# A change to a kernel

A Trainium2 kernel in raw Bass. Each change is traced through the code before it is run; then its result is given, and at the end why.

## The inputs

From the reference program:

~~~python
D_MODEL = 1024
BATCH = 1
SEQ = 512
DEPTH = 2
GRID_W = 64
CTX_LEN = 256
Q_BLOCK = 128
EPS = 1e-6
ROPE_BASE = 10000.0
H_A = 8
Q_LORA = 384
KV_LORA = 256
NOPE_A = 64
ROPE_A = 32
V_A = 64
H_B = 4
DH_B = 64
V_B = 2 * DH_B
D_FF = 2816
CONV_W = 3
QKV_B = H_B * 2 * DH_B
IN_W = Q_LORA + KV_LORA + ROPE_A + 3 * QKV_B + 2 * D_MODEL
N_EVEN = (DEPTH + 1) // 2
N_ODD = DEPTH // 2
POOL_WINDOWS = (2, 4, 8, 16)
POOL_GROUPS = 4
POOL_WIDTH = D_MODEL // 2
POOL_GDIM = POOL_WIDTH // POOL_GROUPS
SGU_GROUPS = 4
SGU_WIDTH = D_MODEL // 2
SGU_GDIM = SGU_WIDTH // SGU_GROUPS
SGU_CHUNK = 128
EVEN_IN = POOL_WIDTH + 2 * SGU_WIDTH
EVEN_MIX = POOL_WIDTH + SGU_WIDTH
NSA_HEADS = 8
NSA_KV_GROUPS = 2
NSA_HPG = NSA_HEADS // NSA_KV_GROUPS
NSA_HEAD_DIM = 64
NSA_WIDTH = NSA_HEADS * NSA_HEAD_DIM
NSA_KV_WIDTH = NSA_KV_GROUPS * NSA_HEAD_DIM
CMP_BLOCK = 32
CMP_STRIDE = 16
CMP_HIDDEN = 128
SEL_BLOCK = 64
SEL_TOPK = 16
WINDOW = 512
FORCE_SCORE = 1.0e4
ROPE_THETA = 500000.0
def setup_inputs(seed=0):
    out = dict(first_inputs(seed))
    for name, value in second_inputs(seed + 1).items():
        if name != "x":
            out[name + "_2"] = value
    return out
def setup_inputs(seed=0):
    import zlib
    import numpy as np
    out = dict(_drawn_inputs(seed))
    spreads = {}
    factors = {'g_mix': 8.0,
     'g_ffn': 3.745,
     'g_q': 8.0,
     'g_kv': 8.0,
     'lam_q1': 7.201,
     'lam_k1': 8.0,
     'lam_q2': 6.692,
     'lam_k2': 7.873,
     'g_sub': 8.0,
     'conv_b': 8.0,
     'ev_sgu_ln_b_2': 6.504,
     'od_cmp_k_pos_2': 8.0}
    for name, (base, spread) in spreads.items():
        noise = np.random.default_rng([zlib.crc32(name.encode()), seed]).standard_normal(out[name].shape)
        drawn = base * np.exp(spread * noise) if base else spread * noise
        out[name] = __import__('jax').numpy.asarray(drawn.astype(out[name].dtype))
    for name, factor in factors.items():
        out[name] = (out[name] * factor).astype(out[name].dtype)
    return out
~~~

## The kernel

This version passes the check below. Parts that the changes do not touch are left out, as marked.

~~~python
import itertools
import math
from contextlib import ExitStack
import numpy as np
from concourse import mybir
P = 128
D = 1024
DC = D // P
N_LAT, N_CTX = 512, 256
N_TOK = N_LAT + N_CTX
CTX, LAT = (0, N_CTX), (N_CTX, N_TOK)
DEPTH = 2
# ... lines 13 to 24 left out
Z_GB = Z_GA + D
# ... lines 26 to 28 left out
TT = T2 // P
# ... lines 30 to 33 left out
NSA_ROPE, NSA_THETA = NSA_D // 4, 500000.0
RET_H, RET_D, RET_THETA = 4, 128, 10000.0
O_Q = 0
O_KC, O_VC, O_KS, O_VS, O_KW, O_VW = (512 + 128 * i for i in range(6))
O_GT = 512 + 768
O_RQ = O_GT + 3 * NSA_H
# ... lines 40 to 46 stand in the diff
F32 = mybir.dt.float32
I32 = mybir.dt.int32
F32R = mybir.dt.float32r
SLOT = 2048
N_SLOTS = 2
HALF_FC = FC // 2
# ... lines 53 to 56 left out
def blocks_of(name):
    def step(start, end, width):
        return [[(a, min(a + width, end))] for a in range(start, end, width)]
    if name == "w_ada":
        return step(0, 6 * D, 256)
    if name == "w_in":
# ... lines 63 to 66 left out
        return blocks + [[(Z_GA + a, Z_GA + a + P), (Z_GB + a, Z_GB + a + P)] for a in range(0, D, P)]
# ... lines 68 to 96 left out
    nk, at, out = ROWS[name] // P, 0, []
    for _ in range(LAYERS[name]):
# ... lines 99 to 108 left out
    at, out = 0, {}
# ... lines 110 to 113 left out
C1, NV1 = columns(VEC1)
# ... lines 115 to 123 left out
        self.sem, self.name, self.step, self.count, self.at = sem, name, step, 0, {}
# ... lines 125 to 128 left out
        self.at[key] = self.count
# ... lines 130 to 133 left out
    def wait_ge(self, signal, *key):
        if signal.known is None:
            return
        self.wait_count(signal.sem, signal.name, signal.known[key] * signal.step)
# ... lines 138 to 143 left out
        self.name, self.views, self.signals = name, views, signals
# ... lines 145 to 147 left out
    def take(self, queue, *key, place=None):
        i = self.n % len(self.views) if place is None else place
        self.n += place is None
        assert key not in self.where, (self.name, key)
        if self.held[i] is not None and self.given_back is not None:
            name, event = self.given_back[self.held[i]]
            queue.wait_ge(self.signals[name], *event)
        self.held[i] = key
        self.where[key] = i
        return self.views[i]
    def at(self, *key):
        return self.views[self.known[key] if self.known else 0]
    def back(self, key, signal, *event):
        self.given[key] = signal.name, event
        return signal(*event)
    def also(self, key, signal, *event):
        self.given[key] = signal.name, event
class Turns:
    def __init__(self, items):
        self.items, self.n = items, 0
    def next(self):
        self.n += 1
        return self.items[(self.n - 1) % len(self.items)]
class Layout:
    def __init__(self, arena, start, end):
        self.arena, self.at, self.end = arena, start, end
# ... lines 174 to 202 left out
        for half in range(2):
# ... lines 204 to 209 left out
        for half in range(2):
# ... lines 211 to 229 left out
def head_items(layer, engine):
# ... lines 231 to 233 left out
    first = {i: x for x, (i, c) in enumerate(slots) if c == 0}
# ... lines 235 to 256 left out
    start, at = [], 0
# ... lines 258 to 268 left out
        lo = scored.get(2 * per_head * (n - 1) - 1, -1) + 1 if n > 1 else 0
        hi = scored[2 * per_head * n] - 1
        for i, step in enumerate(steps):
            plan[lo + i * (hi - lo) // len(steps)]["pieces"].append(step)
    gates = [[] for _ in slots]
# ... lines 274 to 296 left out
        out.extend((what, y) for at, y in ob.get(what, ()) if at == x)
# ... lines 298 to 330 left out
def build(nc, dram, out, book):
    with ExitStack() as ctx:
# ... lines 333 to 335 left out
        ws = ctx.enter_context(nc.sbuf_tensor("split_weights", [P, N_SLOTS * 2 * SLOT], F32R))
        ws = ws[:, :].rearrange("p (i s n) -> p i s n", i=N_SLOTS, s=2)
# ... lines 338 to 353 left out
            s = Signal(ctx.enter_context(nc.semaphore(name)), name, book, step)
            signals[name] = s
            return s
        def buffers(name, views):
            b = Buffers(name, views, book, signals)
            rings.append(b)
# ... lines 360 to 366 stand in the diff
            errands.append(what)
        product = signal("product")
        turned = signal("turned")
        copied = signal("copied")
        squared = signal("squared")
        logged = signal("logged")
        rooted = signal("rooted")
        h_hi = signal("h_hi")
# ... lines 375 to 381 left out
        h_lo = signal("h_lo")
        halves_sum = signal("halves_sum")
        w_lo = signal("w_lo")
        scaled = signal("scaled")
# ... lines 386 to 392 left out
        dotted = signal("ada_dotted")
        modded = signal("modded")
# ... lines 395 to 405 left out
        c_in, ident_in, wide_in, vec_in, lam_in, const_in = (
            load(n) for n in ("c", "ident", "wide", "vec", "lam", "const"))
        small_in = load("vec2")
        first_in = [load(f"first_{b}") for b in range(8)]
        x_in = {(c, s): load(f"x_{c}_{s[0]}") for s in (LAT, CTX) for c in (0, 4)}
# ... lines 411 to 419 left out
        raw = [common(SLOT) for _ in range(N_SLOTS)]
        ident, ones = common(P), common(P)
        stats = common(n_stat, 6)
        silu_c = common(DC, 2)
        eps_col, both_gain, both_eps = common(1), common(DC), common(1)
        wide_at = common.at
        wide = common(2, D)
# ... lines 427 to 429 left out
        rstd = rstd_all.rearrange("p (a b) -> p a b", a=2)
        vec2 = common(DEPTH, NV2)
        vecx = common(NV2X)
        vec = common(DEPTH, NV1)
# ... lines 434 to 436 left out
        X = lay(DC, N_TOK)
# ... lines 438 to 440 left out
        mods = [lay(6 * DC, 2) for _ in range(2)]
        gain = lay(2, DC, 2)
        lam_s = lay(DEPTH, 5)
        gsub_s = lay(DEPTH)
        region = lay.at
        assert region <= hid_at
        def h_part(k, a, b):
            return HS[:, 0, k, a:b], HS[:, 1, k, a:b]
# ... lines 449 to 453 left out
        def vc(l, name, j=0):
            return vec[:, l, C1[name][0] + j:C1[name][0] + j + 1]
        def mod(l, g, c, s):
            return mods[l][:, g * DC + c, s:s + 1]
# ... lines 458 to 481 left out
        def act_prepare():
# ... lines 483 to 488 left out
            if i >= N_SLOTS and book:
                act.wait_ge(product, *book["ended"][blocks[i - N_SLOTS]])
            act.wait_ge(raw_in[raw_slot(key)], *key)
            act.e.activation(ws[:, i % N_SLOTS, 0, 0:nk * w], raw_view(key), ACT.Copy).then_inc(*w_hi(*key))
        def dve_prepare():
# ... lines 494 to 499 left out
            i = block_no[key] % N_SLOTS
            dve.wait_ge(w_hi, *key)
            dve.e.tensor_tensor(ws[:, i, 1, 0:nk * w], raw_view(key), ws[:, i, 0, 0:nk * w].bitcast(F32),
                                ALU.subtract).then_inc(*w_lo(*key))
# ... lines 504 to 512 left out
        def mm(dst, pairs):
            n = len(pairs)
            for i, (a, b) in enumerate(pairs):
                ins = pe.e.matmul(dst, a, b, start=i == 0, stop=i == n - 1)
            return ins
        def mm3(dst, pairs, gates=()):
            n = len(pairs)
            for i, (a, b) in enumerate(pairs):
                if gates:
                    pe.wait_ge(*gates[i])
                pe.e.matmul(dst, a[0], b[0], start=i == 0, stop=False)
# ... lines 524 to 532 stand in the diff
                    a, b = pairs[k]
                    pe.e.matmul(dst, a[0], b[0], start=k == 0, stop=False)
                    pe.e.matmul(dst, a[0], b[1], start=False, stop=False)
                    last.append(pe.e.matmul(dst, a[1], b[0], start=False, stop=k == n - 1))
            return last
        ROOTS, SILU, SIGMOID, GELU = ("natural_log_exp_and_others", "silu_and_others", "sigmoid_and_others",
# ... lines 539 to 541 left out
        def act_square(site, s, c, view, **more):
            row = rows.take(act, site, s, c)[:, 0:view.shape[-1]]
            act.e.activation(row, view, ACT.Square, **more).then_inc(*squared(site, s, c))
        def pe_square(site, s, c, n, w, which):
            pe.wait_ge(squared, site, s, c)
            if c == 0:
                banks.take(pe, site, s, place=6 + which)
            ps = banks.views[6 + which]
            pe.e.matmul(ps[:, 0:w], ones, rows.at(site, s, c)[:, 0:w], start=c == 0, stop=c == n - 1).then_inc(
                *rows.back((site, s, c), product, "square", site, s, c))
        def act_square_summed(site, s, c, n, w, which, view, **more):
            if c == 0:
                act.e.activation(rstd[:, which, 0:w], view, ACT.Square, **more).then_inc(*squared(site, s, c))
            else:
                act_square(site, s, c, view, **more)
        def pool_square_summed(site, s, c, n, w, which):
            if 0 < c < n - 1:
                acc = rstd[:, which, 0:w]
# ... lines 560 to 562 left out
                pool.e.tensor_tensor(acc, acc, rows.at(site, s, c)[:, 0:w], ALU.add).then_inc(
                    *rows.back((site, s, c), pooled, site, s, c))
        def pe_square_summed(site, s, n, w, which):
            pe.wait_ge(pooled, site, s, n - 2)
            pe.wait_ge(squared, site, s, n - 1)
            ps = banks.take(pe, site, s, place=6 + which)
            pe.e.matmul(ps[:, 0:w], ones, rstd[:, which, 0:w], start=True, stop=False)
            pe.e.matmul(ps[:, 0:w], ones, rows.at(site, s, n - 1)[:, 0:w], start=False, stop=True).then_inc(
                *rows.back((site, s, n - 1), product, "square", site, s, n - 1))
        def act_log(site, s, n, w, which, width):
            act.wait_ge(product, "square", site, s, n - 1)
            act.e.activation(rstd[:, which, 0:w], banks.at(site, s)[:, 0:w], ACT.Ln, bias=eps_col,
                             scale=1.0 / width).then_inc(*banks.back((site, s), logged, site, s))
        def act_root(site, s, w, which):
            act.wait_ge(logged, site, s)
            act.e.activation(rstd[:, which, 0:w], rstd[:, which, 0:w], ACT.Exp, scale=-0.5).then_inc(*rooted(site, s))
        scratch = Layout(arena, region, arena_n)
        first_w = [scratch(SLOT) for _ in range(8)]
        junk = scratch(D)
# ... lines 582 to 584 left out
        lam_inits = [0.8 - 0.6 * math.exp(-0.3 * l) for l in range(DEPTH)]
        STREAMS = (LAT, CTX)
        def tokens_of(l):
            return slice(LAT[0] if l == DEPTH - 1 else 0, N_TOK)
        def mine(l):
            return STREAMS[:1] if l == DEPTH - 1 else STREAMS
# ... lines 591 to 660 stand in the diff
                        if before:
                            dve.wait_ge(dotted, *before)
                        before = ("first", b, j, s)
                        dve.e.tensor_tensor_reduce(
                            junk, first_w[b][:, j * D:(j + 1) * D], wide[:, s, :], 1.0, 0.0, ALU.mult, ALU.add,
                            mods[0][:, 2 * b + j, s:s + 1]).then_inc(*dotted(*before))
            dve.wait_ge(lam_in, "k")
# ... lines 668 to 687 stand in the diff
                    v = mods[l][:, g * DC:(g + 1) * DC, s]
                    a = C1["b_ada"][0] + g * DC
                    dve.e.tensor_tensor(v, v, vec[:, l, a:a + DC], ALU.add).then_inc(*modded("bias", l, g, s))
        def dve_gain(l, which, g, gname, streams):
            a = C1[gname][0]
            for s in range(streams):
                dve.wait_ge(modded, "bias", l, g, s)
                dve.e.scalar_tensor_tensor(
                    out=gain[:, which, :, s], in0=mods[l][:, g * DC:(g + 1) * DC, s], scalar=1.0,
                    in1=vec[:, l, a:a + DC], op0=ALU.add, op1=ALU.mult).then_inc(*modded("gain", l, which, s))
        mod_y = {which: buffers(f"mod_{which}", v) for which, v in
# ... lines 699 to 727 stand in the diff
        head_lay = Layout(arena, half_n0, arena_n)
        CQ = head_lay(2, Q_LORA // P, N_TOK, words=split_words)
        CKV = head_lay(2, KV_LORA // P, N_TOK, words=split_words)
        QH, KH = (head_lay(2, 2, N_TOK, words=split_words) for _ in range(2))
        wide_rows = Layout(arena, head_lay.at, arena_n)
        PR = head_lay(3, N_TOK)
        PT = [head_lay(2, 4 * P, words=split_words) for _ in range(2)]
        spare = Layout(arena, wide_at, wide_at + 2 * D)
# ... lines 736 to 739 left out
        KT = wide_rows(N_LAT)
# ... lines 741 to 751 left out
        GS = x_lay(4, N_LAT)
        kr, kr2 = slice(NOPE_A, NOPE_A + ROPE_A), slice(NOPE_A + ROPE_A, P)
        LATENTS = (("cq", CQF, CQ, ((0, 0, 2), (1, 2, 1)), "g_q"), ("ckv", CKVF, CKV, ((2, 0, 2),), "g_kv"))
        def latent_streams(l, name):
            return mine(l) if name == "cq" else STREAMS
        def pe_latents(l):
            for name, dst, _, parts, _ in LATENTS:
                n = dst.shape[1]
                squares = []
                for blk, m0, mn in parts:
                    w = pe_block("w_in", l, blk)
                    side = [(l, name, m, LAT) for m in range(mn)] if blk == 0 else []
# ... lines 764 to 772 stand in the diff
                                ps = banks.take(pe, "latent", l, name, m0 + m, s, place=turn6.next())
                                mm3(ps[:, 0:s[1] - s[0]], [(w(k, m * P, (m + 1) * P), h_part(k, *s)) for k in range(DC)],
                                    h_gates(l, 0, s)).then_inc(*product("latent", l, name, m0 + m, s))
                            if len(squares) >= len(latent_streams(l, name)):
                                pe_square(*squares.pop(0))
                            squares.append(((name, l), s, m0 + m, n, s[1] - s[0], i))
                    pe_ends(("w_in", l, blk), "latent", l, name, m0 + mn - 1, latent_streams(l, name)[-1])
                for q in squares:
                    pe_square(*q)
            w = pe_block("w_in", l, 3)
            for s in STREAMS:
                ps = banks.take(pe, "kr", l, s, place=turn6.next())
                mm3(ps[:, 0:s[1] - s[0]], [(w(k, 0, P), h_part(k, *s)) for k in range(DC)]).then_inc(*product("kr", l, s))
            pe_ends(("w_in", l, 3), "kr", l, CTX)
        def act_latents(l):
            for name, dst, split, parts, _ in LATENTS:
                n = dst.shape[1]
                for blk, m0, mn in parts:
                    act_prepare()
                    for m in range(m0, m0 + mn):
                        for s in latent_streams(l, name):
                            act.wait_ge(product, "latent", l, name, m, s)
                            act.e.activation(dst[:, m, s[0]:s[1]], banks.at("latent", l, name, m, s)[:, 0:s[1] - s[0]],
                                             ACT.Copy).then_inc(
                                *banks.back(("latent", l, name, m, s), copied, name, l, m, s))
                            act.wait_ge(copied, name, l, m, s)
                            act_square((name, l), s, m, dst[:, m, s[0]:s[1]])
                for i, s in enumerate(latent_streams(l, name)):
                    act.wait_ge(*((h_lo, l, 0, CTX, DC - 1) if name == "cq" else (normed, "cq", l, 2, mine(l)[-1])))
# ... lines 802 to 811 left out
            act.wait_ge(product, "kr", l, CTX)
            act.e.activation(KRF[kr, CTX[0]:CTX[1]], banks.at("kr", l, CTX)[kr, 0:N_CTX], ACT.Copy,
                             scale=kc("scale_a")[kr, :]).then_inc(*banks.back(("kr", l, CTX), copied, "kr", l, CTX))
            act.wait_ge(roped, l, "kr")
            act.wait_ge(copied, "kr", l, CTX)
# ... lines 817 to 820 left out
            act.wait_ge(const_in)
            act.e.activation(rot_r, kc("rot_b"), ACT.Copy).then_inc(*w_half("rot_b", l))
        a_scale = float(np.float32((NOPE_A + ROPE_A) ** -0.5))
        def dve_latents(l):
            for name, dst, split, parts, gname in LATENTS:
# ... lines 826 to 828 left out
                for i, s in enumerate(latent_streams(l, name)):
                    dve.wait_ge(rooted, (name, l), s)
# ... lines 831 to 834 left out
                for s in latent_streams(l, name):
                    for m in range(n):
                        hi, lo = (split[:, j, m, s[0]:s[1]] for j in range(2))
                        dve.wait_ge(w_half, name, l, m, s)
                        dve.e.tensor_tensor(lo, dst[:, m, s[0]:s[1]], hi.bitcast(F32), ALU.subtract).then_inc(
# ... lines 840 to 849 left out
            dve.e.tensor_tensor(KRF[kr, lat], KRF[kr, lat], KT[kr, :], ALU.add).then_inc(*roped(l, "kr"))
            for b in range(2):
                for at in (kr, kr2):
                    dve.wait_ge(w_half, "kr", l, b, kr.start)
                    dve.e.scalar_tensor_tensor(out=KH[at, b, 1, :], in0=KRF[kr, :], scalar=1.0 / a_scale,
                                               in1=KH[kr, b, 0, :].bitcast(F32), op0=ALU.mult, op1=ALU.subtract).then_inc(
# ... lines 856 to 890 left out
        def pe_gate(l, m, s, g, w, place):
            n = s[1] - s[0]
            ps = banks.take(pe, "gate", l, m, s, g, place=place)
            mm3(ps[:, 0:n], [(w(k, g * P, (g + 1) * P), h_part(k, *s)) for k in range(DC)]).then_inc(
                *product("gate", l, m, s, g))
            pe_ends(("w_in", l, 6 + H_B + m), "gate", l, m, s, g)
        def pe_heads(l):
# ... lines 898 to 907 left out
            for item in head_items(l, "pe"):
# ... lines 909 to 931 left out
                elif what == "v_b":
# ... lines 933 to 936 left out
                    mm3(ps[:, 0:256], [(h_part(k, t * P, (t + 1) * P), w_v(k, 0, 256)) for k in range(DC)]).then_inc(
                        *product("v_b", l, b, t))
                    pe_ends(("w_in", l, 4 + b), "v_b", l, b, t)
                elif what == "b_qk":
# ... lines 941 to 944 left out
                    mm3(ps[:, 0:s[1] - s[0]], [(w_qk(k, g * P, (g + 1) * P), h_part(k, *s)) for k in range(DC)]).then_inc(
# ... lines 946 to 1006 left out
                elif what == "values":
# ... lines 1008 to 1019 left out
                    for x in range(2):
                        hi, lo = (pt[:, s, 256 * x:256 * x + 256] for s in range(2))
                        first, stop, kt = c == 0 and x == 0, last and x == 1, 2 * c + x
# ... lines 1023 to 1051 left out
        def act_heads(l):
# ... lines 1053 to 1055 left out
            for item in head_items(l, "act"):
# ... lines 1057 to 1158 left out
                elif what == "ob_root":
                    n, = at
                    for s in mine(l):
                        act.wait_ge(product, "ob", l, n, s)
                        act.e.activation(SQ_B[:, n % 2, s[0]:s[1]], banks.at("ob", l, n, s)[:, 0:s[1] - s[0]], ACT.Ln,
                                         bias=eps_col, scale=1.0 / P).then_inc(*banks.back(("ob", l, n, s), logged, "ob", l, n, s))
# ... lines 1165 to 1524 left out
        def pe_ffn(l):
            for half in range(2):
                for m in range(HALF_FC):
                    w = pe_block("w_up", l, half * HALF_FC + m)
                    side = [(l, half, m, LAT, g) for g in range(2)] if (half, m) == (0, 0) else []
                    dst_of = [banks.take(pe, "up", *key, place=turn6.next()) for key in side]
# ... lines 1531 to 1642 left out
        def act_roots(site, l):
            for i, s in enumerate(mine(l)):
                act_log((site, l), s, DC, s[1] - s[0], i, D)
            for i, s in enumerate(mine(l)):
                act_root((site, l), s, s[1] - s[0], i)
# ... lines 1648 to 1678 left out
        ALL = (0, T2)
# ... lines 1680 to 1776 left out
        def pe_side(keys, w, gates, x=None):
            dst_of = [banks.take(pe, *key, place=turn6.next()) for key in keys]
# ... lines 1779 to 1782 left out
        def pe_tokens_side(key, w, width, gates):
            dst_of = [banks.take(pe, *key, tt, place=turn6.next()) for tt in range(TT)]
# ... lines 1785 to 1796 left out
        def pe_out_linear(name, site):
            gates = [(h_lo, site, ALL, k) for k in range(DC)]
# ... lines 1799 to 2187 left out
        def pe_odd_keys(site):
            gates = pre_gates(site)
# ... lines 2190 to 2465 left out
        def nsa_order(engine):
            first = {u: n for n, (u, c) in enumerate(chunk_list) if c == 0}
# ... lines 2468 to 2562 left out
        def act_nsa():
            act_tables(ROOTS)
            for what, *at in nsa_order("act"):
# ... lines 2566 to 2577 left out
                elif what == "scores":
# ... lines 2579 to 2584 left out
                    for br in range(2):
                        act.e.activation(nsa_row(i, br), banks.at("nsa_s", i, br)[:, 0:nsa_row(i, br).shape[-1]], ACT.Exp,
                                         bias=st[:, br:br + 1], accum_out=st[:, 2 + br:3 + br]).then_inc(
# ... lines 2588 to 2725 left out
        def pe_retention():
            outs = []
            for what, h in RET_ORDER:
# ... lines 2729 to 2750 left out
                elif what == "mean":
                    ps = banks.take(pe, "ret_mean", h, place=turn6.next())
                    pe.wait_ge(copied, "ret_o", h)
# ... lines 2754 to 2759 left out
                elif what == "out":
# ... lines 2761 to 2764 left out
                    pe.wait_ge(h_lo, "od_y", ALL, k)
# ... lines 2766 to 2774 left out
        def act_retention():
            act_tables(SILU)
            for what, h in RET_ORDER:
                x = h % 2
                r = rstd[:, x, :]
                if what == "g":
# ... lines 2781 to 2783 left out
                    act.e.activation(RG[:, h, :], RG[:, h, :], ACT.Silu).then_inc(*copied("ret_g", h))
# ... lines 2785 to 2793 left out
                elif what == "log":
# ... lines 2795 to 2798 left out
                    act.e.activation(r, banks.at("ret_var", h), ACT.Ln, bias=eps5, scale=1.0 / P).then_inc(
                        *banks.back(("ret_var", h), logged, "ret", h))
                elif what == "root":
                    act.wait_ge(logged, "ret", h)
                    act.e.activation(r, r, ACT.Exp, scale=-0.5).then_inc(*rooted("ret", h))
                elif what == "split":
# ... lines 2805 to 2807 left out
                    act.e.activation(h2_part(k, *ALL)[0], OY[:, k, :], ACT.Copy).then_inc(*h_hi("od_y", ALL, k))
        def dve_retention():
            dve.wait_ge(dec_in)
            for what, h in RET_ORDER:
# ... lines 2812 to 2828 left out
                elif what == "mean":
                    dve.wait_ge(product, "ret_mean", h)
                    dve.e.scalar_tensor_tensor(out=RO[x], in0=banks.at("ret_mean", h), scalar=-1.0 / P, in1=RO[x],
                                               op0=ALU.mult, op1=ALU.add).then_inc(
                        *banks.back(("ret_mean", h), conv, "ret", h))
                elif what == "root":
                    dve.wait_ge(rooted, "ret", h)
# ... lines 2836 to 2838 left out
                    dve.wait_ge(copied, "ret_g", h)
                    dve.e.tensor_tensor(OY[:, 4 + h, :], r, RG[:, h, :], ALU.mult).then_inc(*normed("ret", h))
                elif what == "split":
                    hi, lo = h2_part(h, *ALL)
                    dve.wait_ge(h_hi, "od_y", ALL, h)
                    dve.e.tensor_tensor(lo, OY[:, h, :], hi.bitcast(F32), ALU.subtract).then_inc(*h_lo("od_y", ALL, h))
# ... lines 2845 to 2851 left out
        def sp_errand(what, *rest):
            if what == "raw":
# ... lines 2854 to 2857 left out
                if n >= N_SLOTS:
                    raw_free_waits(freed[n - N_SLOTS])
                slot = slots[key] = n if n < N_SLOTS else slots[freed[n - N_SLOTS]]
                _, nk, w = block_shape(*key)
                sp.e.dma_start(raw[slot][:, 0:nk * w], flat(*key)).then_inc(*raw_in[slot](*key))
# ... lines 2863 to 2874 left out
            elif what == "store_gate":
                l, m, s, g = rest
                j = gate_no(l, m, s, g)
                sp.wait_ge(copied, "gate", l, m, s, g)
                sp.e.dma_start(g_store[EARLY.index(m), :, g, s[0]:s[1]], GS[:, j % 4, 0:s[1] - s[0]]).then_inc(
                    *gate_out[j % 4](l, j))
            elif what == "load_gate":
# ... lines 2882 to 2891 left out
                sp.e.dma_start(PG[:, x:x + 2, 0:s[1] - s[0]], g_store[EARLY.index(m), :, :, s[0]:s[1]]).then_inc(
                    *gate_in[i % 2](l, m, s))
            elif what == "store_wide":
                sp.wait_ge(activated, "wide")
                sp.e.dma_start(wide_store, wide.rearrange("p a b -> p (a b)")).then_inc(*wide_out())
            elif what == "load_wide":
# ... lines 2898 to 2900 left out
                sp.e.dma_start(wide.rearrange("p a b -> p (a b)"), wide_store).then_inc(*wide_back(l))
            elif what == "ada":
                i, (l, b, j), last = rest
                if last:
                    sp.wait_ge(dotted, *last[0:3], last[3] - 1)
# ... lines 2906 to 2909 left out
                sp.e.dma_start(ADA[i], flat("w_ada", l, b)[:, j * D:(j + 1) * D]).then_inc(*ada_in[i](l, b, j))
            elif what == "load_o":
                l, k = rest
                first = sum(p["kind"] == "A" for p in pairs_of(mine(l)))
                for i in range(2):
                    sp.wait_ge(o_out[i], l, first - 2 + (first + i) % 2)
# ... lines 2916 to 2919 left out
            elif what == "store_x":
                sp.wait_ge(conv, "down", 0, 1, DC - 1, CTX)
                sp.e.dma_start(x_store.rearrange("p (c t) -> p c t", c=DC), X[:, :, LAT[0]:LAT[1]]).then_inc(*x_out())
            elif what == "load_x":
                l, = rest
                for s in mine(l):
                    sp.wait_ge(h_lo, ("merged", l), s, DC - 1)
                for s in mine(l):
                    for c in (0, 4):
                        src = dram["x_t"].rearrange("(c p) t -> p c t", p=P)[:, c:c + 4, s[0]:s[1]] if l == 0 else \
                            x_store.rearrange("p (c t) -> p c t", c=DC)[:, c:c + 4, :]
                        sp.e.dma_start(X[:, c:c + 4, s[0]:s[1]], src).then_inc(*x_back[c, s](l))
            elif what == "even":
                sp_even()
            elif what == "positions":
                sp.wait_ge(product, "ev_w_out", DC - 1)
                sp.e.dma_start(posf.bitcast(I32), dram["positions"]).then_inc(*pos_in())
            elif what == "odd":
                sp.wait_ge(h_lo, "mix_1", DC - 1)
                for kv in range(2):
                    sp.e.dma_start(W1[kv].rearrange("p j n -> p (j n)"), flat("cmp_w1", kv, 0)).then_inc(*cmp_in[kv]())
            elif what == "cmp_w2":
                sp.wait_ge(product, "square", "mix_1", ALL, DC - 1)
                sp.e.dma_start(W2, dram["cmp_w2"].rearrange("a p n -> p a n")).then_inc(*w2_in())
            elif what == "decay":
                sp.wait_ge(product, "nsa_o", len(NSA_PAIRS) - 1)
                sp.e.dma_start(DEC, dram["decay"].rearrange("p (h t) -> p h t", h=RET_H)).then_inc(*dec_in())
# ... lines 2947 to 2952 left out
        wide_store = nc.dram_tensor("wide_store", (P, 2 * D), F32).ap()
        x_store = nc.dram_tensor("x_store", (P, DC * N_LAT), F32).ap()
        def site_of(l):
            return ("x0", 0) if l == 0 else ("x2", 0)
        def vector_program():
            dve_setup()
# ... lines 2959 to 2967 stand in the diff
                dve_out(l)
                dve_modulate(l, 1, 3, ("x1", l))
                dve_ffn(l)
                if l == 0:
                    errand("store_x")
            errand("even")
            dve_both()
            for l in range(DEPTH):
# ... lines 2976 to 2985 left out
        def tensor_program():
            pe_setup()
            for l in range(DEPTH):
                pe_latents(l)
                pe_heads(l)
                pe_merge(l)
                pe_out(l)
                pe_ffn(l)
            for l in range(DEPTH):
                (pe_even, pe_odd)[l](f"mix_{l}")
                pe_out_linear(("ev_w_out", "od_w_out")[l], ("ev_y", "od_y")[l])
# ... lines 2997 to 3005 stand in the diff
                act_out(l)
                act_modulate(l, 1, 3)
                act_ffn(l)
                if l < DEPTH - 1:
                    act_roots("x2", l)
            act_last(1)
            for l in range(DEPTH):
# ... lines 3013 to 3020 left out
        def pool_program():
            pool_setup()
            for l in range(DEPTH):
# ... lines 3024 to 3027 left out
            for l in range(DEPTH):
# ... lines 3029 to 3037 left out
        def sync_program():
# ... lines 3039 to 3041 left out
            sp.wait_ge(added, ("ffn", DEPTH - 1), DC - 1)
# ... lines 3043 to 3086 left out
        a, _ = cols[name]
# ... lines 3088 to 3110 left out
    half = NSA_ROPE // 2
# ... lines 3112 to 3193 left out
def kernel(**inputs):
# ... lines 3195 to 3198 left out
    for _ in range(2):
        nc = bacc.Bacc("TRN2", target_bir_lowering=False, num_devices=1,
                       dynamic_dma_scratch_size=64)
        dram = {n: nc.dram_tensor(n + "_dram", a.shape, mybir.dt.from_np(a.dtype), kind="ExternalInput").ap()
# ... lines 3203 to 3207 left out
~~~

## The check

Each version is built for the chip and then run in the instruction-level simulator with its race detector on. The run must end, and the outputs must be finite and agree with the reference within bounds. A version can fail by a data race, a semaphore race, a deadlock, NaN or inf, wrong values, a read of memory that it has not written, or a refusal by the build. The simulator fills memory that was never written with NaN and refuses most reads of bytes that still belong to an earlier tile.

## Change 1, to the kernel above

~~~diff
--- before.py
+++ after.py
@@ -40,7 +40,8 @@
 O_RK, O_RV, O_RG = O_RQ + 512, O_RQ + 1024, O_RQ + 1536
 assert SEL_TOPK >= T2 // SEL_BLOCK and WINDOW >= T2
 MASKED = -1.0e30
-ADA_ON_PE = (0, 2, 4)
+ADA_ON_PE = (0, 4, 5, 3, 7)
+ADA_ON_DVE = (1, 2, 6)
 ALU = mybir.AluOpType
 ACT = mybir.ActivationFunctionType
 AX = mybir.AxisListType
@@ -360,7 +361,7 @@
             return b
         pe, act, dve, pool, sp = (Queue() for _ in range(5))
         banks = buffers("bank", [psum[:, b * BANK:(b + 1) * BANK] for b in range(8)])
-        turn6 = Turns(list(range(6)))
+        turn6 = Turns([3, 4, 5, 0, 1, 2])
         gen = Turns([4, 5, 7])
         errands = []
         def errand(*what):
@@ -524,9 +525,11 @@
                 pe.e.matmul(dst, a[0], b[1], start=False, stop=False)
                 ins = pe.e.matmul(dst, a[1], b[0], start=False, stop=i == n - 1)
             return ins
-        def mm3_side(products, gates):
+        def mm3_side(products, gates, behind=None):
             n = len(gates)
             for k in range(n):
+                if behind and k:
+                    behind(k - 1)
                 pe.wait_ge(*gates[k])
                 last = []
                 for dst, pairs in products:
@@ -591,70 +594,107 @@
         def sp_setup():
             sp.e.dma_start(silu_c, dram["c_pair"].rearrange("(c p) t -> p c t", p=P)).then_inc(*c_in())
             sp.e.dma_start(ident, dram["ident"]).then_inc(*ident_in())
-            for b in range(8):
+            def ada(b):
                 at, nk, w = block_shape("w_ada", 0, b)
                 sp.e.dma_start(first_w[b], dram["w_ada"][at:at + P * nk * w].rearrange("(p n) -> p n", p=P)).then_inc(
                     *first_in[b]())
-                if b == 0:
-                    sp.e.dma_start(wide, dram["c_wide"]).then_inc(*wide_in())
-                if b == 5:
-                    x_src = dram["x_t"].rearrange("(c p) t -> p c t", p=P)
-                    for s in STREAMS:
-                        for c in (0, 4):
-                            sp.e.dma_start(X[:, c:c + 4, s[0]:s[1]], x_src[:, c:c + 4, s[0]:s[1]]).then_inc(
-                                *x_in[c, s]())
+            def x(s):
+                for c in (0, 4):
+                    sp.e.dma_start(X[:, c:c + 4, s[0]:s[1]], dram["x_t"].rearrange("(c p) t -> p c t", p=P)[
+                        :, c:c + 4, s[0]:s[1]]).then_inc(*x_in[c, s]())
+            ada(0)
+            sp.e.dma_start(wide, dram["c_wide"]).then_inc(*wide_in())
+            for b in (1, 4, 2, 5, 6):
+                ada(b)
+            x(LAT)
             sp.e.dma_start(vec, dram["vec1"].rearrange("l p n -> p l n")).then_inc(*vec_in())
             sp.e.dma_start(lam_q, dram["lam"][:, 0].rearrange("l p a n -> p l a n")).then_inc(*lam_in("q"))
             sp.e.dma_start(lam_k, dram["lam"][:, 1].rearrange("l p a n -> p l a n")).then_inc(*lam_in("k"))
+            sp_errand("raw")
+            ada(3)
+            ada(7)
+            x(CTX)
             sp.e.dma_start(const, dram["const1"]).then_inc(*const_in())
             sp.e.dma_start(vec2, dram["vec2"].rearrange("l p n -> p l n")).then_inc(*small_in("vec2"))
             sp.e.dma_start(vecx, dram["vec2x"]).then_inc(*small_in("vecx"))
+            sp_errand("raw")
         def pool_setup():
             pool.e.memset(ones, 1.0).then_inc(*filled("ones"))
             pool.e.memset(eps_col, EPS).then_inc(*filled("eps"))
+        def ada_row(b):
+            return first_w[b][0:2, 0:2 * P]
+        def pe_ada(b):
+            w = first_w[b].rearrange("p (k n) -> p k n", k=DC)
+            ps = banks.take(pe, "ada", b, place=ADA_ON_PE.index(b) % 3)
+            pe.wait_ge(first_in[b])
+            mm(ps[0:2, 0:2 * P], [(silu_c[:, k, :], w[:, k, :]) for k in range(DC)]).then_inc(*product("ada", b))
+        def pe_ada_turn(b):
+            ps = banks.views[ADA_ON_PE.index(b) % 3]
+            pe.wait_ge(copied, "ada_row", b)
+            for j in range(2):
+                ins = pe.e.transpose(ps[:, 2 * (P + j):2 * (P + j) + 2], ada_row(b)[:, j * P:(j + 1) * P], ident[0:2, 0:2])
+            ins.then_inc(*turned("ada", b))
+        def act_ada(b):
+            act.wait_ge(product, "ada", b)
+            act.e.activation(ada_row(b), banks.at("ada", b)[0:2, 0:2 * P], ACT.Copy).then_inc(*copied("ada_row", b))
+            act.wait_ge(turned, "ada", b)
+            act.e.activation(mods[0][:, 2 * b:2 * b + 2, :],
+                             banks.at("ada", b)[:, 2 * P:2 * P + 4].rearrange("p (a b) -> p a b", b=2), ACT.Copy).then_inc(
+                *banks.back(("ada", b), copied, "ada", b))
         def pe_setup():
             pe.wait_ge(activated, "silu_c")
             pe.wait_ge(filled, "ones")
             pe.wait_ge(ident_in)
-            for b in ADA_ON_PE:
-                w = first_w[b].rearrange("p (k n) -> p k n", k=DC)
-                ps = banks.take(pe, "ada", b, place=turn6.next())
-                pe.wait_ge(first_in[b])
-                for j in range(2):
-                    ins = mm(ps[:, 2 * j:2 * j + 2],
-                             [(w[:, k, j * P:(j + 1) * P], silu_c[:, k, :]) for k in range(DC)])
-                ins.then_inc(*product("ada", b))
-            for i, s in enumerate(STREAMS):
-                for c in range(DC):
-                    pe_square(("x0", 0), s, c, DC, s[1] - s[0], i)
+            for b in ADA_ON_PE[0:3]:
+                pe_ada(b)
+                pe_ada_turn(b)
+            for c in range(DC):
+                pe_square(("x0", 0), LAT, c, DC, N_LAT, 0)
+            pe_ada(3)
+            pe_ada_turn(3)
+            pe_ada(7)
+        def pe_behind_first(k):
+            if k == 0:
+                pe_ada_turn(7)
+            else:
+                pe_square(("x0", 0), CTX, k - 1, DC, N_CTX, 1)
         def act_setup():
             act.wait_ge(c_in)
             act.e.activation(silu_c, silu_c, ACT.Silu).then_inc(*activated("silu_c"))
             act.wait_ge(wide_in)
             act.e.activation(wide, wide, ACT.Silu).then_inc(*activated("wide"))
             act_tables(ROOTS)
-            for b in ADA_ON_PE:
-                act.wait_ge(product, "ada", b)
-                act.e.activation(mods[0][:, 2 * b:2 * b + 2, :],
-                                 banks.at("ada", b)[:, 0:4].rearrange("p (a b) -> p a b", b=2), ACT.Copy).then_inc(
-                    *banks.back(("ada", b), copied, "ada", b))
+            for b in ADA_ON_PE[0:3]:
+                act_ada(b)
             act.wait_ge(filled, "eps")
-            for i, s in enumerate(STREAMS):
-                for c in range(DC):
-                    act.wait_ge(x_in[c // 4 * 4, s])
-                    act_square(("x0", 0), s, c, X[:, c, s[0]:s[1]])
+            for c in range(DC):
+                act.wait_ge(x_in[c // 4 * 4, LAT])
+                act_square(("x0", 0), LAT, c, X[:, c, LAT[0]:LAT[1]])
             act.wait_ge(dotted, "lam")
             act.e.activation(lam_s[:, :, 2:4], lam_s[:, :, 0:2], ACT.Exp).then_inc(*exped("lam"))
             act_prepare()
+            act_log(("x0", 0), LAT, DC, N_LAT, 0, D)
+            act_root(("x0", 0), LAT, N_LAT, 0)
+        def act_first_modulate():
+            for c in range(DC):
+                act_high(0, 0, 0, 0, LAT, c)
+                if c == 0:
+                    act_ada(3)
+                elif c == 2:
+                    act_ada(7)
+                if c:
+                    act.wait_ge(x_in[(c - 1) // 4 * 4, CTX])
+                    act_square(("x0", 0), CTX, c - 1, X[:, c - 1, CTX[0]:CTX[1]])
+            act_square(("x0", 0), CTX, DC - 1, X[:, DC - 1, CTX[0]:CTX[1]])
+            act_log(("x0", 0), CTX, DC, N_CTX, 1, D)
+            act_root(("x0", 0), CTX, N_CTX, 1)
+            for c in range(DC):
+                act_high(0, 0, 0, 1, CTX, c)
         def dve_setup():
-            for _ in range(N_SLOTS):
-                errand("raw")
             dve.wait_ge(activated, "wide")
             errand("store_wide")
             before = None
-            for b in range(8):
-                if b in ADA_ON_PE:
-                    continue
+            for b in ADA_ON_DVE:
                 dve.wait_ge(first_in[b])
                 for j in range(2):
                     for s in range(2):
@@ -668,20 +708,49 @@
             dve.e.tensor_tensor(lam_p, lam_q, lam_k, ALU.mult).then_inc(*modded("lam_p"))
             dve.wait_ge(modded, "lam_p")
             dve.e.tensor_reduce(lam_s[:, :, 0:2], lam_p, AX.X, ALU.add).then_inc(*dotted("lam"))
+            dve.wait_ge(vec_in)
+            for l in range(DEPTH):
+                dve.e.tensor_scalar(gsub_s[:, l:l + 1], vc(l, "g_sub"), (1.0 - lam_inits[l]), None, ALU.mult).then_inc(
+                    *modded("g_sub", l))
+            dve.wait_ge(copied, "ada", 5)
+            dve_first_gain(0, 0)
+            dve_first_gain(0, 1)
             dve.wait_ge(exped, "lam")
             for l in range(DEPTH):
                 dve.e.scalar_tensor_tensor(
                     out=lam_s[:, l, 4:5], in0=lam_s[:, l, 3:4], scalar=-lam_inits[l], in1=lam_s[:, l, 2:3],
                     op0=ALU.add, op1=ALU.subtract).then_inc(*modded("lam", l))
-            dve.wait_ge(vec_in)
-            for l in range(DEPTH):
-                dve.e.tensor_scalar(gsub_s[:, l:l + 1], vc(l, "g_sub"), (1.0 - lam_inits[l]), None, ALU.mult).then_inc(
-                    *modded("g_sub", l))
-            dve.wait_ge(copied, "ada", ADA_ON_PE[-1])
-            dve.wait_ge(small_in, "vecx")
-            dve.wait_ge(const_in)
-            dve.wait_ge(dotted, *before)
             dve_prepare()
+        def dve_first_gain(half, s):
+            at = half * DC // 2
+            for g in range(2):
+                v = mods[0][:, g * DC + at:g * DC + at + DC // 2, s]
+                a = C1["b_ada"][0] + g * DC + at
+                dve.e.tensor_tensor(v, v, vec[:, 0, a:a + DC // 2], ALU.add).then_inc(*modded("bias", 0, g, half, s))
+            dve.wait_ge(modded, "bias", 0, 1, half, s)
+            a = C1["g_mix"][0] + at
+            dve.e.scalar_tensor_tensor(
+                out=gain[:, 0, at:at + DC // 2, s], in0=v, scalar=1.0, in1=vec[:, 0, a:a + DC // 2],
+                op0=ALU.add, op1=ALU.mult).then_inc(*modded("gain", 0, 0, half, s))
+        def dve_first_modulate():
+            for i, s in enumerate(STREAMS):
+                n = s[1] - s[0]
+                if i:
+                    dve.wait_ge(const_in)
+                    dve.wait_ge(small_in, "vecx")
+                dve.wait_ge(rooted, ("x0", 0), s)
+                dve.wait_ge(modded, "gain", 0, 0, i, i)
+                for c in range(DC + 1):
+                    if i == 0 and c == DC // 2:
+                        dve.wait_ge(copied, "ada", 7)
+                        dve.wait_ge(dotted, "first", 6, 1, 1)
+                        dve_first_gain(1, 0)
+                        dve_first_gain(1, 1)
+                        dve.wait_ge(modded, "gain", 0, 0, 1, 1)
+                    if c < DC:
+                        dve_scale(0, 0, i, s, c)
+                    if c:
+                        dve_low(0, 0, 0, i, s, c - 1)
         def dve_mods(l, groups, streams):
             for g in groups:
                 for s in range(streams):
@@ -699,29 +768,35 @@
                  ((0, mod_rows), (1, [arena[:, ffn_rows_at + i * T2:ffn_rows_at + (i + 1) * T2] for i in range(2)]))}
         def dve_modulate(l, which, shift_group, site):
             for i, s in enumerate(STREAMS if which == 0 else mine(l)):
-                n = s[1] - s[0]
                 dve.wait_ge(rooted, site, s)
                 dve.wait_ge(modded, "gain", l, which, i)
                 for c in range(DC + 1):
                     if c < DC:
-                        y = mod_y[which].take(dve, l, s, c)[:, 0:n]
-                        dve.e.scalar_tensor_tensor(
-                            out=y, in0=X[:, c, s[0]:s[1]], scalar=gain[:, which, c, i:i + 1], in1=rstd[:, i, 0:n],
-                            op0=ALU.mult, op1=ALU.mult).then_inc(*scaled(l, which, s, c))
+                        dve_scale(l, which, i, s, c)
                     if c:
-                        hi, lo = h_part(c - 1, *s)
-                        y = mod_y[which].at(l, s, c - 1)[:, 0:n]
-                        dve.wait_ge(h_hi, l, which, s, c - 1)
-                        dve.e.scalar_tensor_tensor(
-                            out=lo, in0=y, scalar=mod(l, shift_group, c - 1, i), in1=hi.bitcast(F32), op0=ALU.add,
-                            op1=ALU.subtract).then_inc(*mod_y[which].back((l, s, c - 1), h_lo, l, which, s, c - 1))
+                        dve_low(l, which, shift_group, i, s, c - 1)
+        def dve_scale(l, which, i, s, c):
+            n = s[1] - s[0]
+            y = mod_y[which].take(dve, l, s, c)[:, 0:n]
+            dve.e.scalar_tensor_tensor(
+                out=y, in0=X[:, c, s[0]:s[1]], scalar=gain[:, which, c, i:i + 1], in1=rstd[:, i, 0:n],
+                op0=ALU.mult, op1=ALU.mult).then_inc(*scaled(l, which, s, c))
+        def dve_low(l, which, shift_group, i, s, c):
+            hi, lo = h_part(c, *s)
+            y = mod_y[which].at(l, s, c)[:, 0:s[1] - s[0]]
+            dve.wait_ge(h_hi, l, which, s, c)
+            dve.e.scalar_tensor_tensor(
+                out=lo, in0=y, scalar=mod(l, shift_group, c, i), in1=hi.bitcast(F32), op0=ALU.add,
+                op1=ALU.subtract).then_inc(*mod_y[which].back((l, s, c), h_lo, l, which, s, c))
         def act_modulate(l, which, shift_group):
             for i, s in enumerate(STREAMS if which == 0 else mine(l)):
                 for c in range(DC):
-                    hi, _ = h_part(c, *s)
-                    act.wait_ge(scaled, l, which, s, c)
-                    act.e.activation(hi, mod_y[which].at(l, s, c)[:, 0:s[1] - s[0]], ACT.Identity,
-                                     bias=mod(l, shift_group, c, i)).then_inc(*h_hi(l, which, s, c))
+                    act_high(l, which, shift_group, i, s, c)
+        def act_high(l, which, shift_group, i, s, c):
+            hi, _ = h_part(c, *s)
+            act.wait_ge(scaled, l, which, s, c)
+            act.e.activation(hi, mod_y[which].at(l, s, c)[:, 0:s[1] - s[0]], ACT.Identity,
+                             bias=mod(l, shift_group, c, i)).then_inc(*h_hi(l, which, s, c))
         def h_gates(l, which, s):
             return [(h_lo, l, which, s, c) for c in range(DC)]
         half_n0 = arena_n // 2
@@ -764,9 +839,12 @@
                     dst_of = [banks.take(pe, "latent", *key, place=turn6.next()) for key in side]
                     if side:
                         last = mm3_side([(ps, [(w(k, m * P, (m + 1) * P), h_part(k, *LAT)) for k in range(DC)])
-                                         for m, ps in enumerate(dst_of)], h_gates(l, 0, LAT))
+                                         for m, ps in enumerate(dst_of)], h_gates(l, 0, LAT), None if l else pe_behind_first)
                         for key, ins in zip(side, last):
                             ins.then_inc(*product("latent", *key))
+                        if l == 0:
+                            for c in (DC - 2, DC - 1):
+                                pe_square(("x0", 0), CTX, c, DC, N_CTX, 1)
                     for m in range(mn):
                         for i, s in enumerate(latent_streams(l, name)):
                             if (l, name, m0 + m, s) not in side:
@@ -2959,9 +3037,11 @@
             for l in range(DEPTH):
                 if l:
                     dve.wait_ge(dotted, l, 7, 1, 1)
-                dve_mods(l, [0, 1], 2)
-                dve_gain(l, 0, 1, "g_mix", 2)
-                dve_modulate(l, 0, 0, site_of(l))
+                    dve_mods(l, [0, 1], 2)
+                    dve_gain(l, 0, 1, "g_mix", 2)
+                    dve_modulate(l, 0, 0, site_of(l))
+                else:
+                    dve_first_modulate()
                 dve_latents(l)
                 dve_heads(l)
                 dve_merge(l)
@@ -2997,9 +3077,11 @@
                 pe_glu(l, f"ffn_{l}")
         def scalar_program():
             act_setup()
-            act_roots("x0", 0)
             for l in range(DEPTH):
-                act_modulate(l, 0, 0)
+                if l:
+                    act_modulate(l, 0, 0)
+                else:
+                    act_first_modulate()
                 act_latents(l)
                 act_heads(l)
                 act_merge(l)
~~~

### Trace

1. Hunks in order.
- `ADA_ON_PE` becomes (0, 4, 5, 3, 7), and `ADA_ON_DVE` is (1, 2, 6).
- `turn6` is rotated to start at bank 3.
- `mm3_side` gains `behind`, called before gate k.
- `sp_setup` reorders the loads and calls `sp_errand("raw")` twice. `dve_setup` loses its two raw errands.
- The ada product becomes a [2,256] row in PSUM, an ACT copy into `first_w[b][0:2, 0:256]`, two PE transposes to columns 256..259, and an ACT copy into `mods[0]`.
- Of the squares, `pe_setup` and `act_setup` cover only LAT. CTX squares and, on ACT, ada 3 and ada 7 move into the first modulate.
- `dve_first_gain` and `dve_first_modulate` split the gain in halves; `dve_scale`, `dve_low` and `act_high` are factored out.
- `pe_latents` passes `pe_behind_first` for layer 0. The vector and scalar programs branch on `l`.

2. Are the new operands legal? `mm(ps[0:2, 0:2*P], [(silu_c[:, k, :], w[:, k, :])...])` has stationary [128,2], moving [128,256] and output [2,256]: 1 KiB of a 2 KiB bank. The transpose takes in [2,128] and identity [2,2], giving [128,2] at 256+2j. Columns 256..259 do not overlap 0..255. The second transpose may clear bits over the whole bank, but the Trainium skill's PSUM page says only bits are cleared, not data, and nothing accumulates there afterwards. The regrouping `(a b)` with b=2 gives a=j and b=stream, matching `mods[0][:, 2b+j, s]`. Values agree.

3. Does the ACT write into `first_w[b]` collide with its reader? `act_ada` does `act.wait_ge(product, "ada", b)`, and the increment sits on the last of eight matmuls, so the weights have been read and the DMA had landed before them. PE waits `copied, "ada_row", b` before transposing. Blocks 1, 2 and 6, which DVE reads, never get a row. Closed by those two waits.

4. Banks. The indices mod 3 place ada 0, 4, 5, 3, 7 in banks 0, 1, 2, 0, 1. `take` for ada 3 waits the return of ada 0 through `copied("ada", 0)`; ada 7 waits that of ada 4. Both returns come from earlier ACT work. The side products take banks 3 and 4, LAT squares 6, CTX squares 7. So the group open in banks 3 and 4 is not cleared by the transpose in bank 1 or the squares in 7. Later `turn6` yields 5, 0, 1, 2, and `take` waits the ada holders.

5. Does the interleaving disturb the `product` count? In `mm3_side`, behind(6) runs before the k=7 matmuls and counts square CTX 5. The two latent increments are then assigned to the k=7 final matmuls, in order. Only afterwards do squares 6 and 7 count. Count order equals PE issue order, and the PE page says matmuls finish in program order.

6. Deadlock in setup? PE: ada 0, turn 0, ada 4, turn 4, ada 5, turn 5, LAT squares, ada 3, turn 3, ada 7. ACT: `act_ada` 0, 4, 5, then LAT squares, the wait on `dotted, "lam"`, prepare, log, root. DVE waits `copied, "ada", 5` only after issuing `dotted("lam")`, then waits `exped`, which ACT issues after the LAT squares. PE serves those squares with no DVE wait. Turn 3 needs `copied("ada_row", 3)`, which ACT issues after `act_high` c=0. That needs scaled 0, so rooted LAT, so square LAT 7, which PE issued before ada 3. No cycle.

7. Deadlock in the first modulate? The first trips go as follows.
- DVE: scale 0; scale 1, low 0; scale 2, low 1.
- ACT: high 0, ada 3; high 1, square CTX 0; high 2, ada 7, square CTX 1.
- PE: gate 0, products, then behind(0), which is turn 7 waiting on the row copy of ada 7.

That copy needs scaled 2, so low 0 and perhaps low 1 if the ring is short; neither needs PE at k=1. ACT then waits `turned` 7, which PE gives after gate 0.

Middle trip: DVE at c=4 has done scale 0..3 and low 0..2, and waits `copied, "ada", 7`. ACT issues that after high 2 only. It proceeds.

Last trip: ACT emits high 7, square 6, square 7. With a rows ring of R entries, square j needs PE square j-R, which sits behind gate j-R+1. ACT has already passed high j-R+1, so DVE can deliver that low half. Any R of one or more progresses. Log CTX then waits square CTX 7, which PE issues right after the side product.

8. Are the modulation values complete before use? Chunks 0..3 of group 0 come from blocks 0 and 1; chunks 8..11 come from 4 and 5. `copied, "ada", 5` covers 0, 4 and 5 by count. Block 1 ended before the chain's waits in blocks 2 and 6: each dot waits its predecessor. Second half: blocks 2 and 6 through `dotted, "first", 6, 1, 1`, and 3 and 7 through `copied, "ada", 7`.

After the loop in `dve_first_gain`, `v` is group 1 as the gain needs, and `modded("bias", 0, 1, half, s)` is waited, which by count includes group 0. LAT waits gain key (0,0,0,0), meaning half 0 and stream 0; from c=4 it waits (0,0,1,1). CTX waits (0,0,1,1), the last gain of all. ACT's bias read follows `scaled`, hence those waits.

9. Removed waits. `const_in` and `vecx` are now waited on DVE before the CTX scale. `act_latents` waits kr CTX before `scale_a`, and that product follows h_lo CTX. X reads by DVE follow `rooted` per stream, whose squares waited `x_in`. `vec_in` is waited before `g_sub` and the first gain. The `junk` write and the `wide` reads of the last dot are covered through `dotted("lam")` and `exped`.

10. SP. The two raw errands have n=0 and n=1, below N_SLOTS, so no free-waits run; nothing ahead of x(CTX) waits. The counter's initialisation lies in left-out lines.

11. Do early writes overlap `first_w[3]` and `first_w[7]`, which now live into the LAT modulation? The writes are HS and `mod_rows`. `first_w` starts at `region`, after mods and gain. HS's and `mod_rows`' definitions are left out, so this cannot be settled from the page. ACT's square rows already ran beside the old DVE dots. Latent outputs on ACT come after `act_ada(7)` and after CTX scaling, hence after all ada work.

12. No fault was found on the printed lines. The riskiest new access is the ACT row write and PE transposes of block 7 inside an open accumulation; it is closed by `pe.wait_ge(copied, "ada_row", b)` and the separate bank 1. The remaining doubt is whether the unseen `mod_rows` overlaps `first_w[3]` or `first_w[7]`, which would show as a race. The forecast is a pass.

Verdict before the run: it passes the check (chance of passing: 80 in 100).

### Result

The version passed the check.

## Why change 1 passed

A near version failed with a semaphore race:

~~~text
SemaphoreRace: DVE (I-145) waits for semaphore $142 vec2_loaded >= 16, which can be met by SP (I-29704) (incremented it to 16) and also by SP (I-29706) (incremented it to 32): on hardware the wait may pass after either.
~~~

From that version to this one:

~~~diff
--- before.py
+++ after.py
@@ -616,7 +616,7 @@
             x(CTX)
             sp.e.dma_start(const, dram["const1"]).then_inc(*const_in())
+            sp.e.dma_start(vec2, dram["vec2"].rearrange("l p n -> p l n")).then_inc(*small_in("vec2"))
             sp.e.dma_start(vecx, dram["vec2x"]).then_inc(*small_in("vecx"))
             sp_errand("raw")
-            sp.e.dma_start(vec2, dram["vec2"].rearrange("l p n -> p l n")).then_inc(*small_in("vec2"))
         def pool_setup():
             pool.e.memset(ones, 1.0).then_inc(*filled("ones"))
~~~

The place that could most easily break is the DVE wait `dve.wait_ge(small_in, "vecx")`, now in `dve_first_modulate`. Both `small_in("vec2")` and `small_in("vecx")` count on one semaphore, and `wait_ge` waits for `signal.known[key] * signal.step`. The rule: a wait on a key is sound here only when the key's count needs every load counted up to it and no later load can supply that count early.

In this version `sp_setup` issues `vec2` first and `vecx` second. The key `"vecx"` therefore stands for 32, which needs both loads whole, whichever finishes first.

The near version issued `vecx` first and `vec2` after the second `sp_errand("raw")`. The key then stood for 16. The message shows this: DVE I-145 waits for `vec2_loaded >= 16`, met by SP I-29704 (to 16) or SP I-29706 (to 32). `vec2_loaded` is the semaphore of `small_in = load("vec2")`, and in the near version's `sp_setup` the `vecx` load and then the `vec2` load increment it, in that order.

The message reports a breach of the rule, and the Trainium skill's DMA page supports the rule: completion is not FIFO per issuing engine, and two DMAs sharing a semaphore can fill each other's count. A chip run of either version is not run.

The kernel before the change had the same order, `vec2` then `vecx`.

The trace in hindsight. The forecast was right. Steps 4 to 8 decided it: their bank places, product counts and trip orders recount correctly. One aside in step 7 is false, without effect on the forecast: the row copy of ada 7 cannot need low 1, "if the ring is short" or not, because DVE issues scale 2 before low 1; a ring of one view would instead block scale 1 on low 0, which follows it. Step 9 is the thin one: it records that "`const_in` and `vecx` are now waited on DVE" but never works out which count the `"vecx"` key means, nor that `vec2` shares its semaphore, so it passed over the very line the near version breaks. Step 1 likewise notes only that `sp_setup` "reorders the loads". Step 11 rested on left-out definitions of HS and `mod_rows`, and step 10 on a left-out counter; the pass settles for the simulator that no race arises from them.

To carry over. When a change reorders DMA loads that count on one semaphore, work out the value each waited key now stands for, and check that the waited key is that of the last of them in issue order, so that its count needs them all, or that each load issued after the waited one is ordered after the wait or after the loads that the wait counts.
